# Overflow-tile path of the MoE dispatch: the gather's row index is finished on GpSimd in buffers of its own, ordered by engine drains

A Trainium2 kernel in raw Bass, reviewed for correctness before it was run.

## The reference

~~~python
import jax, jax.numpy as jnp
from jax import lax
import numpy as np
D_MODEL = 1024
BATCH = 1
SEQ = 512
DEPTH = 1
DEC_BATCH = 8
DEC_SEQ = 4
PAST_LEN = 4096
PAGE_SIZE = 128
D_RNN = D_MODEL
N_LRU_BLOCKS = 16
LRU_BLOCK = D_RNN // N_LRU_BLOCKS
LRU_CONV_W = 4
LRU_C = 8.0
D_CONV = D_MODEL
CONF_CONV_W = 31
N_EXPERTS = 16
N_GROUPS = 4
EXPERTS_PER_GROUP = N_EXPERTS // N_GROUPS
TOP_K = 2
D_EXPERT = D_MODEL // 2
N_IN = 2 * D_RNN + 2 * D_CONV + 2 * D_MODEL
SPLITS = [D_RNN, 2 * D_RNN, 2 * D_RNN + D_CONV, 2 * D_RNN + 2 * D_CONV, 2 * D_RNN + 2 * D_CONV + D_MODEL]
RMS_EPS = 1e-6
LN_EPS = 1e-5
kernel_name = 'hawk_conformer_moe_adaln_step'
def rmsnorm(x, g):
    xf = x.astype(jnp.float32)
    y = xf * lax.rsqrt(jnp.mean(xf * xf, axis=-1, keepdims=True) + RMS_EPS)
    return (y * g.astype(jnp.float32)).astype(x.dtype)
def layernorm(x, g, b):
    xf = x.astype(jnp.float32)
    mu = jnp.mean(xf, axis=-1, keepdims=True)
    xc = xf - mu
    var = jnp.mean(xc * xc, axis=-1, keepdims=True)
    y = xc * lax.rsqrt(var + LN_EPS) * g.astype(jnp.float32) + b.astype(jnp.float32)
    return y.astype(x.dtype)
def causal_dwconv(u, buf, w, b):
    width = w.shape[0]
    full = jnp.concatenate([buf.astype(u.dtype), u], axis=1)
    y = lax.conv_general_dilated(full, w[:, None, :].astype(u.dtype), window_strides=(1,),
                                 padding='VALID', dimension_numbers=('NWC', 'WIO', 'NWC'),
                                 feature_group_count=u.shape[-1])
    return y + b.astype(u.dtype), full[:, -(width - 1):]
def rg_lru(x, h0, start, wa, ba, wx, bx, lam):
    bsz, t_len, ch = x.shape
    f32 = jnp.float32
    xf = x.astype(f32)
    xb = xf.reshape(bsz, t_len, N_LRU_BLOCKS, LRU_BLOCK)
    r = jax.nn.sigmoid(jnp.einsum('bthi,hij->bthj', xb, wa.astype(f32)).reshape(bsz, t_len, ch) + ba.astype(f32))
    i = jax.nn.sigmoid(jnp.einsum('bthi,hij->bthj', xb, wx.astype(f32)).reshape(bsz, t_len, ch) + bx.astype(f32))
    log_a = -LRU_C * r * jax.nn.softplus(-lam.astype(f32))
    a = jnp.exp(log_a)
    mult = jnp.sqrt(-jnp.expm1(2.0 * log_a))
    reset = ((start + jnp.arange(t_len)) == 0)[None, :, None]
    a = jnp.where(reset, 0.0, a)
    mult = jnp.where(reset, 1.0, mult)
    bterm = mult * i * xf
    bterm = bterm.at[:, 0].add(a[:, 0] * h0.astype(f32))
    def comb(left, right):
        a1, b1 = left
        a2, b2 = right
        return a1 * a2, a2 * b1 + b2
    _, h = lax.associative_scan(comb, (a, bterm), axis=1)
    return h.astype(x.dtype), h[:, -1]
def moe(h, w_router, b_router, w_gate, w_up, w_down):
    bsz, t_len, d = h.shape
    hf = h.reshape(bsz * t_len, d)
    logits = hf.astype(jnp.float32) @ w_router.astype(jnp.float32) + b_router.astype(jnp.float32)
    probs = jax.nn.softmax(logits, axis=-1)
    grp_top, _ = lax.top_k(probs.reshape(-1, N_GROUPS, EXPERTS_PER_GROUP), TOP_K)
    grp = jnp.argmax(grp_top.sum(-1), axis=-1)
    in_grp = (jnp.arange(N_EXPERTS) // EXPERTS_PER_GROUP)[None, :] == grp[:, None]
    vals, idx = lax.top_k(jnp.where(in_grp, probs, -1.0), TOP_K)
    wts = vals / jnp.sum(vals, axis=-1, keepdims=True)
    combine = jnp.sum(jax.nn.one_hot(idx, N_EXPERTS, dtype=jnp.float32) * wts[..., None], axis=1)
    out = jnp.zeros(hf.shape, jnp.float32)
    for e in range(N_EXPERTS):
        ye = (jax.nn.silu(hf @ w_gate[e]) * (hf @ w_up[e])) @ w_down[e]
        out = out + combine[:, e:e + 1] * ye.astype(jnp.float32)
    return out.astype(h.dtype).reshape(bsz, t_len, d)
def layer(x, c, start, h0, lru_buf, conf_buf, w_ada, b_ada, g_mix, g_ffn, w_in, b_in,
          lru_conv_w, lru_conv_b, lru_wa, lru_ba, lru_wx, lru_bx, lru_lambda, w_lru_o,
          conf_conv_w, conf_conv_b, conf_ln_g, conf_ln_b, w_conf_o, w_out,
          w_router, b_router, w_gate, w_up, w_down):
    mod = jax.nn.silu(c) @ w_ada + b_ada
    sh1, sc1, gt1, sh2, sc2, gt2 = jnp.split(mod[:, None, :], 6, axis=-1)
    hm = rmsnorm(x, g_mix) * (1.0 + sc1) + sh1
    proj = hm @ w_in + b_in
    u_lru, gate_lru, conf_a, conf_b, bg_lru, bg_conf = jnp.split(proj, SPLITS, axis=-1)
    xc, new_lru_buf = causal_dwconv(u_lru, lru_buf, lru_conv_w, lru_conv_b)
    hseq, h_last = rg_lru(xc, h0, start, lru_wa, lru_ba, lru_wx, lru_bx, lru_lambda)
    out_a = (hseq * jax.nn.gelu(gate_lru)) @ w_lru_o
    glu = conf_a * jax.nn.sigmoid(conf_b)
    dc, new_conf_buf = causal_dwconv(glu, conf_buf, conf_conv_w, conf_conv_b)
    out_b = jax.nn.silu(layernorm(dc, conf_ln_g, conf_ln_b)) @ w_conf_o
    merged = jax.nn.sigmoid(bg_lru) * out_a + jax.nn.sigmoid(bg_conf) * out_b
    x = x + gt1 * (merged @ w_out)
    hf = rmsnorm(x, g_ffn) * (1.0 + sc2) + sh2
    x = x + gt2 * moe(hf, w_router, b_router, w_gate, w_up, w_down)
    return x, h_last, new_lru_buf, new_conf_buf
def setup_inputs(seed: int = 0) -> dict:
    key = jax.random.key(seed)
    ks = jax.random.split(key, 40)
    f32 = jnp.float32
    nrm = lambda k, s, sc: jax.random.normal(k, s, f32) * sc
    a0 = jax.random.uniform(ks[20], (DEPTH, D_RNN), f32, 0.9, 0.999)
    s = a0 ** (1.0 / LRU_C)
    lam = jnp.log(s) - jnp.log1p(-s)
    return {
        'x_prompt': nrm(ks[0], (BATCH, SEQ, D_MODEL), 1.0),
        'x_sample': nrm(ks[1], (DEC_BATCH, DEC_SEQ, D_MODEL), 1.0),
        'state_lru_h': nrm(ks[2], (DEPTH, DEC_BATCH, D_RNN), 0.5),
        'state_lru_conv': nrm(ks[3], (DEPTH, DEC_BATCH, LRU_CONV_W - 1, D_RNN), 1.0),
        'state_conf_conv': nrm(ks[4], (DEPTH, DEC_BATCH, CONF_CONV_W - 1, D_CONV), 1.0),
        'c_prompt': nrm(ks[5], (BATCH, D_MODEL), 1.0),
        'c_sample': nrm(ks[6], (DEC_BATCH, D_MODEL), 1.0),
        'w_ada': nrm(ks[7], (DEPTH, D_MODEL, 6 * D_MODEL), 0.5 * D_MODEL ** -0.5),
        'b_ada': nrm(ks[8], (DEPTH, 6 * D_MODEL), 0.02),
        'g_mix': 1.0 + nrm(ks[9], (DEPTH, D_MODEL), 0.05),
        'g_ffn': 1.0 + nrm(ks[10], (DEPTH, D_MODEL), 0.05),
        'w_in': nrm(ks[11], (DEPTH, D_MODEL, N_IN), D_MODEL ** -0.5),
        'b_in': nrm(ks[12], (DEPTH, N_IN), 0.02),
        'lru_conv_w': nrm(ks[13], (DEPTH, LRU_CONV_W, D_RNN), LRU_CONV_W ** -0.5),
        'lru_conv_b': nrm(ks[14], (DEPTH, D_RNN), 0.02),
        'lru_wa': nrm(ks[15], (DEPTH, N_LRU_BLOCKS, LRU_BLOCK, LRU_BLOCK), LRU_BLOCK ** -0.5),
        'lru_ba': nrm(ks[16], (DEPTH, D_RNN), 0.02),
        'lru_wx': nrm(ks[17], (DEPTH, N_LRU_BLOCKS, LRU_BLOCK, LRU_BLOCK), LRU_BLOCK ** -0.5),
        'lru_bx': nrm(ks[18], (DEPTH, D_RNN), 0.02),
        'lru_lambda': lam,
        'w_lru_o': nrm(ks[19], (DEPTH, D_RNN, D_MODEL), D_RNN ** -0.5),
        'conf_conv_w': nrm(ks[21], (DEPTH, CONF_CONV_W, D_CONV), CONF_CONV_W ** -0.5),
        'conf_conv_b': nrm(ks[22], (DEPTH, D_CONV), 0.02),
        'conf_ln_g': 1.0 + nrm(ks[23], (DEPTH, D_CONV), 0.05),
        'conf_ln_b': nrm(ks[24], (DEPTH, D_CONV), 0.02),
        'w_conf_o': nrm(ks[25], (DEPTH, D_CONV, D_MODEL), D_CONV ** -0.5),
        'w_out': nrm(ks[26], (DEPTH, D_MODEL, D_MODEL), D_MODEL ** -0.5),
        'w_router': nrm(ks[27], (D_MODEL, N_EXPERTS), D_MODEL ** -0.5),
        'b_router': nrm(ks[28], (N_EXPERTS,), 0.01),
        'w_gate': nrm(ks[29], (DEPTH, N_EXPERTS, D_MODEL, D_EXPERT), D_MODEL ** -0.5),
        'w_up': nrm(ks[30], (DEPTH, N_EXPERTS, D_MODEL, D_EXPERT), D_MODEL ** -0.5),
        'w_down': nrm(ks[31], (DEPTH, N_EXPERTS, D_EXPERT, D_MODEL), D_EXPERT ** -0.5),
        'g_final': 1.0 + nrm(ks[32], (D_MODEL,), 0.05),
    }
def reference(x_prompt, x_sample, state_lru_h, state_lru_conv, state_conf_conv, c_prompt, c_sample,
              w_ada, b_ada, g_mix, g_ffn, w_in, b_in, lru_conv_w, lru_conv_b, lru_wa, lru_ba,
              lru_wx, lru_bx, lru_lambda, w_lru_o, conf_conv_w, conf_conv_b, conf_ln_g, conf_ln_b,
              w_conf_o, w_out, w_router, b_router, w_gate, w_up, w_down, g_final):
    xp, xs = x_prompt, x_sample
    hp_list, lcp_list, ccp_list = [], [], []
    hs_list, lcs_list, ccs_list = [], [], []
    for l in range(DEPTH):
        lw = (w_ada[l], b_ada[l], g_mix[l], g_ffn[l], w_in[l], b_in[l], lru_conv_w[l], lru_conv_b[l],
              lru_wa[l], lru_ba[l], lru_wx[l], lru_bx[l], lru_lambda[l], w_lru_o[l],
              conf_conv_w[l], conf_conv_b[l], conf_ln_g[l], conf_ln_b[l], w_conf_o[l], w_out[l],
              w_router, b_router, w_gate[l], w_up[l], w_down[l])
        h0p = jnp.zeros((BATCH, D_RNN), jnp.float32)
        lbp = jnp.zeros((BATCH, LRU_CONV_W - 1, D_RNN), xp.dtype)
        cbp = jnp.zeros((BATCH, CONF_CONV_W - 1, D_CONV), xp.dtype)
        xp, hp, lcp, ccp = layer(xp, c_prompt, 0, h0p, lbp, cbp, *lw)
        xs, hs, lcs, ccs = layer(xs, c_sample, PAST_LEN, state_lru_h[l], state_lru_conv[l],
                                 state_conf_conv[l], *lw)
        hp_list.append(hp); lcp_list.append(lcp); ccp_list.append(ccp)
        hs_list.append(hs); lcs_list.append(lcs); ccs_list.append(ccs)
    y_prompt = rmsnorm(xp, g_final)
    y_sample = rmsnorm(xs, g_final)
    return (y_prompt, y_sample,
            jnp.stack(hp_list), jnp.stack(lcp_list), jnp.stack(ccp_list),
            jnp.stack(hs_list), jnp.stack(lcs_list), jnp.stack(ccs_list))
_drawn_inputs = setup_inputs
def setup_inputs(seed=0):
    import zlib
    import numpy as np
    out = dict(_drawn_inputs(seed))
    spreads = {}
    factors = {'lru_ba': 8.0, 'lru_bx': 6.71, 'conf_conv_b': 6.421, 'conf_ln_b': 8.0}
    for name, (base, spread) in spreads.items():
        noise = np.random.default_rng([zlib.crc32(name.encode()), seed]).standard_normal(out[name].shape)
        drawn = base * np.exp(spread * noise) if base else spread * noise
        out[name] = __import__('jax').numpy.asarray(drawn.astype(out[name].dtype))
    for name, factor in factors.items():
        out[name] = (out[name] * factor).astype(out[name].dtype)
    return out
~~~

## The kernel before

This version passed the check below.

Parts that the change does not touch are left out, as marked.

~~~python
from contextlib import ExitStack
import concourse.bass as bass
from concourse import mybir
F32 = mybir.dt.float32
BF16 = mybir.dt.bfloat16
I32 = mybir.dt.int32
ALU = mybir.AluOpType
ACT = mybir.ActivationFunctionType
AX = mybir.AxisListType.X
P = 128
D = 1024
KC = D // P
TP = 512
NS, TS = 8, 4
TSAMP = NS * TS
T = TP + TSAMP
HALF = T // 2
NSEQ = 1 + NS
TILES = [P, P, P, P, TSAMP]
NT = len(TILES)
GC = 4
GW = GC * P
W3, W30 = 3, 30
NE, NG, EG = 16, 4, 4
DE = D // 2
CAP = P
MORE = (T - 1) // P
MAX_OVER = 2 * T * 4 // (4 * P + 1)
RMS_EPS, LN_EPS = 1e-6, 1e-5
assert MORE == 4
R_LCONV, R_H0, R_CW, R_LW = 0, 24, 32, 63
R_CB, R_LNG, R_LNB, R_BA, R_BX, R_LAM, R_GMIX, R_LB, R_BIN = 67, 68, 69, 70, 71, 72, 73, 74, 75
NVEC = 81
G_U, G_GATE, G_CA, G_CB, G_BL, G_BC = 0, 2, 4, 6, 8, 10
# ... lines 35 to 43 left out
def build(nc, a):
    stream = weight_stream()
    NSTREAM = len(stream)
    RING = 3
    assert NSTREAM % RING == 0
    with ExitStack() as ctx:
        def sb(name, shape, dt=F32):
            return ctx.enter_context(nc.sbuf_tensor(name, shape, dt))
        def sem(name):
            return ctx.enter_context(nc.semaphore(name))
# ... lines 54 to 71 left out
        mod2 = carve(region_c, KC * T, (8 * GW,))
        dc = carve(region_c, 0, (KC, T))
        z = carve(region_c, KC * T, (KC, T))
        u = carve(region_c, 2 * KC * T, (KC, W3 + T))
        merged = carve(region_c, 2 * KC * T, (KC, T))
        hm = carve(region_b, 0, (KC, T))
        glu = carve(region_b, 4352, (KC, W30 + T))
        glu_s = region_b[:, 8944:8944 + KC * NS * (W30 + TS)].rearrange(
            "p (k s t) -> p k s t", k=KC, s=NS)
        sg = carve(region_b, 11120, (2, T))
        ln_mean = carve(region_b, 4352, (T,))
        ln_rstd = carve(region_b, 4352 + T, (T,))
        ln_sq = carve(region_b, 4352 + 2 * T, (2, T))
        x1 = carve(region_b, 4352, (NT, D))
        gt1_bc = carve(region_b, 0, (2, D))
        g2_bc = carve(region_b, 2 * D, (2, D))
        sh2_bc = carve(region_b, 9472, (2, D))
        vec = carve(region_d, 0, (D,))
        sconf = carve(region_d, D, (2, D))
        crow = carve(region_d, 3 * D, (D,))
        xc = carve(region_d, 0, (GC, T))
        tt = carve(region_d, GC * T, (GC, T))
        ii = carve(region_d, 2 * GC * T, (GC, T))
        rec = carve(region_d, 3 * GC * T, (GC, T))
        hf = carve(region_d, 0, (2, D))
        hft = carve(region_d, 2 * D, (2, KC, P))
        xg = carve(region_d, 0, (2, D))
        xgt = carve(region_d, 2 * D, (KC, P))
        act_g = carve(region_d, 3 * D, (DE,))
        act_t = carve(region_d, 3 * D + DE, (DE // P, P))
        yb = carve(region_d, 4 * D, (2, D))
        gt2_bc = carve(region_d, 6 * D, (2, D))
        last_h = carve(region_d, 0, (D,))
        prod = carve(region_e, 0, (TS, NS, 31))
        bg = carve(region_e, 0, (GC, T))
        u_s = region_e[:, 1728:2176].rearrange("p (k s t) -> p k s t", k=KC, s=NS)
        last_glu = carve(region_e, 0, (D,))
        last_u = carve(region_e, D, (D,))
        gffn_bc = carve(region_e, 0, (D,))
        gfin_bc = carve(region_e, D, (D,))
        ya = carve(ring_a, 0, (2, D))
        yc = carve(ring_a, 2 * D, (2, D))
        yo = carve(ring_a, 4 * D, (2, D))
        junk = carve(ring_a, 6 * D, (D,))
        regs = (ring_a, region_c)
        wg = [carve(r, 0, (KC, DE)) for r in regs]
        wu = [carve(r, 4096, (KC, DE)) for r in regs]
        wd = [carve(r, 8192, (DE // P, D)) for r in regs]
        ident = sb("ident", [P, P])
        ones = sb("ones", [P, P])
        tri = sb("tri", [P, P])
        rt = sb("rt", [P, KC, NVEC])
        sct = sb("sct", [P, KC, NSEQ])
        gate_w = [sb("wa_bd", [P, KC, P]), sb("wx_bd", [P, KC, P])]
        hlast = sb("hlast", [P, KC, 1 + TSAMP])
        modt = sb("modt", [P, 2 * KC, NSEQ])
        amod = sb("amod", [P, KC, NSEQ])
        sp4 = sb("sp4", [P, KC])
        spt = sb("spt", [P, 4, KC])
        ssq = sb("ssq", [P, NT])
        rstd = sb("rstd", [P, NT])
        nt1 = sb("nt1", [P, NT])
        eps_ln = sb("eps_ln", [P, 1])
        hst = sb("hst", [P, 2, GC * NS])
        iota_e = sb("iota_e", [P, NE])
        grp_e = sb("grp_e", [P, NE])
        iota_g = sb("iota_g", [P, NG])
        base_e = sb("base_e", [P, NE])
        slot_row = sb("slot_row", [P, P], BF16)
        tokid = sb("tokid", [P, NT, 2], BF16)
        valid = sb("valid", [P, NT])
        wr = sb("wr", [P, KC, NE])
        br = sb("br", [P, NE])
        zero_row = region_e[:, 0:D]
        iota_tmp = region_d[:, 8192:8192 + P].bitcast(I32)
        ps = ctx.enter_context(nc.psum_tensor("ps", [P, 8, 512], F32))
        mod_scr = nc.dram_tensor("mod_scr", (NSEQ, 6 * D), F32, kind="Internal").ap()
        hf_scr = nc.dram_tensor("hf_scr", (T, D), F32, kind="Internal").ap()
        y_scr = nc.dram_tensor("y_scr", ((NE + MAX_OVER) * CAP, D), F32, kind="Internal").ap()
        rb = region_b[:, 2 * D:2 * D + 8 * NT * NE].rearrange("p (j t e) -> p j t e", j=8, t=NT)
        lg, pr, m16, oh1, oh2, key, r6, r7 = (rb[:, j] for j in range(8))
        rank = lg
        rs = sb("rs", [P, 12, NT])
        gsb = region_b[:, 2 * D + 640:2 * D + 740].rearrange("p (j t g) -> p j t g", j=5, t=NT)
        selb = region_b[:, 2 * D + 740:2 * D + 820].rearrange("p (t e) -> p t e", t=NT)
        w12 = sb("w12", [P, 2, NT])
        slot_i = sb("slot_i", [P, 2, NT], I32)
        mb = region_e[:, 0:NT * P].bitcast(BF16).rearrange("p (s t r) -> p s t r", s=2, t=NT)
        idx_f = sb("idx_f", [P, 2, 2])
        idx_i = sb("idx_i", [P, NE], I32)
        cnt = sb("cnt", [P, NE])
        ovf = region_b[:, 3 * D:3 * D + NE * MORE].rearrange("p (e j) -> p e j", j=MORE)
        ovr = region_b[:, 3 * D + 64:3 * D + 64 + 3 * NE * MORE].rearrange("p (a c) -> p a c", a=3)
        ovi = sb("ovi", [P, NE * MORE])
        ovm = region_e[:, 0:2 * MAX_OVER * NE * MORE].rearrange("p (j k c) -> p j k c", j=2, k=MAX_OVER)
        ovk = sb("ovk", [P, MAX_OVER])
        ovt_f = sb("ovt_f", [P, 3, MAX_OVER])
        ovt = sb("ovt", [P, 1 + MAX_OVER], I32)
        ov4 = sb("ov4", [P, NE])
        ovkey = sb("ovkey", [P, NT])
        w_full = [sem(f"w_full{s}") for s in range(RING)]
        ada_ps = sem("ada_ps")
        crow_in = sem("crow_in")
        vec_in = sem("vec_in")
        sconf_in = sem("sconf_in")
        bd_in = sem("bd_in")
        bd_zero = sem("bd_zero")
        x_in = sem("x_in")
        bias_in = sem("bias_in")
        bias2_in = sem("bias2_in")
        ada_act = sem("ada_act")
        ssq_clear = sem("ssq_clear")
        x1_half = sem("x1_half")
        idx_cp = sem("idx_cp")
        ov_key = sem("ov_key")
        slot_ok = sem("slot_ok")
        y_clear = sem("y_clear")
        zero_ok = sem("zero_ok")
        consts = sem("consts")
        pool_step = sem("pool_step")
        dve_step = sem("dve_step")
        act_step = sem("act_step")
        csilu = sem("csilu")
        c_tr = sem("c_tr")
        sct_ok = sem("sct_ok")
        vec_tr = sem("vec_tr")
        rt_ok = sem("rt_ok")
        sconf_tr = sem("sconf_tr")
        sconf_ok = sem("sconf_ok")
        ada_ok = sem("ada_ok")
        modt_tr = sem("modt_tr")
        modt_ok = sem("modt_ok")
        xn_ok = sem("xn_ok")
        ssq_ok = sem("ssq_ok")
        rms_ask = sem("rms_ask")
        rms_sqrt = sem("rms_sqrt")
        rstd_ok = sem("rstd_ok")
        x_tr = sem("x_tr")
        hm_dve = sem("hm_dve")
        hm_act = sem("hm_act")
        pairs = sem("pairs")
        pair_act = sem("pair_act")
        pair_dve = sem("pair_dve")
        conv_new = sem("conv_new")
        prod_ok = sem("prod_ok")
        prod_used = sem("prod_used")
        conv_ok = sem("conv_ok")
        dc_ok = sem("dc_ok")
        us_ok = sem("us_ok")
        xc_ok = sem("xc_ok")
        sp_exp = sem("sp_exp")
        sp_ask = sem("sp_ask")
        sp_ok = sem("sp_ok")
        t_ok = sem("t_ok")
        i_ok = sem("i_ok")
        t_copied = sem("t_copied")
        sqrt_ok = sem("sqrt_ok")
        z_ok = sem("z_ok")
        last_tr = sem("last_tr")
        last_sb = sem("last_sb")
        mean_ok = sem("mean_ok")
        cent_ok = sem("cent_ok")
        sq_ok = sem("sq_ok")
        sq_used = sem("sq_used")
        sd_ok = sem("sd_ok")
        ln_ok = sem("ln_ok")
        sn_ok = sem("sn_ok")
        merged_ok = sem("merged_ok")
        mod_store = sem("mod_store")
        bc_in = sem("bc_in")
        x1_in = sem("x1_in")
        out_ps = sem("out_ps")
        x1_ok = sem("x1_ok")
        hf_dve = sem("hf_dve")
        hf_sum = sem("hf_sum")
        hf_store = [sem(f"hf_store{s}") for s in range(2)]
        hft_tr = sem("hft_tr")
        hft_act = sem("hft_act")
        hft_dve = sem("hft_dve")
        lg_ps = sem("lg_ps")
        lg_ok = sem("lg_ok")
# ... lines 253 to 349 left out
        LAST_DMAS = (1 + NS) + (1 + NS) + 2
        block = ctx.enter_context(nc.Block())
        @block.sync
        def _(sp):
# ... lines 354 to 425 left out
            def load_expert(e, s, used):
                for w, src, full, q in ((wg, a["w_gate"], wg_full, gate_ps), (wu, a["w_up"], wu_full, up_ps),
                                        (wd, a["w_down"], wd_full, y_ps)):
                    if used is not None:
                        sp.wait_ge(q, used)
                    sp.dma_start(w[s], src[0, bass.ds(e, 1)].rearrange("e (k p) n -> p (e k) n", p=P))\
                      .then_inc(full[s], 16)
            used(sp, NSTREAM - 2)
# ... lines 434 to 445 left out
            with sp.If(n_over > 0):
                with sp.Fori(0, n_over) as k:
                    e = sp.value_load(ovt[0:1, bass.ds(k, 1)], min_val=0, max_val=NE - 1)
                    sp.wait_ge(ov_st, k * 16)
                    for w, src in ((wg, a["w_gate"]), (wu, a["w_up"]), (wd, a["w_down"])):
                        sp.dma_start(w[0], src[0, bass.ds(e, 1)].rearrange("e (k p) n -> p (e k) n", p=P))\
                          .then_inc(ov_w, 16)
            with sp.Else():
# ... lines 454 to 463 left out
        def _(pool):
# ... lines 465 to 467 left out
            ch.do(g.memset(tri[:, :], 0.0))
            ch.wait()
            g.affine_select(out=ident[:, :], in_=ident[:, :], compare_op=ALU.not_equal, fill=1.0,
                            base=0, pattern=[[-1, P]], channel_multiplier=1).then_inc(consts, 1)
            g.affine_select(out=tri[:, :], in_=tri[:, :], compare_op=ALU.is_ge, fill=1.0,
                            base=0, pattern=[[-1, P]], channel_multiplier=1).then_inc(consts, 1)
            g.memset(ones[:, :], 1.0).then_inc(consts, 1)
            for w in gate_w:
                g.memset(w[:, :, :], 0.0).then_inc(bd_zero, 1)
            g.memset(zero_row, 0.0).then_inc(zero_ok, 1)
            def table(dst, pattern, n, cm=0, base=0):
                r = dst.shape[0]
                ch.link(g.iota(iota_tmp[0:r, 0:n], pattern=pattern, base=base, channel_multiplier=cm))
                ch.link(g.tensor_copy(dst, iota_tmp[0:r, 0:n]))
            table(iota_e[:, :], [[1, NE]], NE)
            table(grp_e[:, :], [[1, NG], [0, EG]], NE)
            table(iota_g[:, :], [[1, NG]], NG)
            table(base_e[:, :], [[CAP, NE]], NE)
            table(slot_row[:, :], [[1, P]], P)
            table(tokid[:, :, 0], [[0, NT]], NT, cm=1)
            table(tokid[:, :, 1], [[1, NT]], NT)
            table(ovi[:, :], [[1, NE * MORE]], NE * MORE)
            table(ovk[:, :], [[1, MAX_OVER]], MAX_OVER)
            table(ov4[:, :], [[MORE, NE]], NE)
            ch.link(g.memset(valid[:, :], 0.0))
            ch.link(g.memset(valid[:, 0:NT - 1], 1.0))
            ch.link(g.memset(valid[0:TSAMP, NT - 1:NT], 1.0))
            g.memset(eps_ln[:, :], LN_EPS).then_inc(consts, 1)
            pool.wait_ge(rt_ok, 1)
            for k in range(KC):
                g.tensor_copy(u_s[:, k, :, 0:W3], rt[:, k, R_LCONV:R_LCONV + NS * W3]
                              .rearrange("p (s j) -> p s j", j=W3)).then_inc(us_ok, 1)
            g.memset(u[:, :, 0:W3], 0.0).then_inc(us_ok, 1)
            g.memset(glu[:, :, 0:W30], 0.0).then_inc(conv_new, 1)
            pool.wait_ge(y_clear, 16)
            pool.wait_ge(sconf_ok, 4)
            for k in range(KC):
                pool.wait_ge(conv_ok, k + 1)
                ch.link(g.tensor_copy(glu_s[:, k, :, W30:], seqs(glu[:, k, W30 + TP:])))
                if k:
                    pool.wait_ge(prod_used, k)
                taps = rt[:, k, R_CW:R_CW + 31].unsqueeze(1).to_broadcast([P, NS, 31])
                for s in range(TS):
                    ins = g.tensor_tensor(prod[:, s], glu_s[:, k, :, s:s + 31], taps, ALU.mult)
                ins.then_inc(prod_ok, 1)
            pool.wait_ge(last_sb, 1)
            g.dma_start(a["ccp"][0, 0], last_glu[0:W30, :]).then_inc(last_out, 16)
            for s in range(NS):
                g.dma_start(a["ccs"][0, s, W30 - TS:, :], last_glu[W30 + TS * s:W30 + TS * (s + 1), :])\
                 .then_inc(last_out, 16)
            pool.wait_ge(last_sb, 2)
            g.dma_start(a["lcp"][0, 0], last_u[0:W3, :]).then_inc(last_out, 16)
            for s in range(NS):
                r = W3 + TS * (s + 1)
                g.dma_start(a["lcs"][0, s], last_u[r - W3:r, :]).then_inc(last_out, 16)
            pool.wait_ge(last_sb, 3)
            g.dma_start(a["hp"][0], last_h[0:1, :]).then_inc(last_out, 16)
            g.dma_start(a["hs"][0], last_h[TS:TS * NS + 1:TS, :]).then_inc(last_out, 16)
            for t in range(NT):
                n = TILES[t]
                pool.wait_ge(hf_dve, t + 1)
                if t == 0:
                    pool.wait_ge(bc_in, 16 * 10)
                g.tensor_tensor(hf[0:n, t % 2, :], hf[0:n, t % 2, :], sh2_bc[0:n, t // 4, :], ALU.add)\
                 .then_inc(hf_sum, 1)
                pool.wait_ge(hf_sum, t + 1)
                g.dma_start(hf_scr[t * P:t * P + n, :], hf[0:n, t % 2, :]).then_inc(hf_store[t % 2], 16)
            pool.wait_ge(hf_store[0], 16 * 3)
            pool.wait_ge(hf_store[1], 16 * 2)
            def gather(e, s):
                g.indirect_dma_start(out=xg[:, s, :], out_offset=None, in_=hf_scr,
                                     in_offset=bass.IndirectOffsetOnAxis(ap=idx_i[:, e:e + 1], axis=0))\
                 .then_inc(xg_full[s], 16)
            def store(e, s):
                g.dma_start(y_scr[e * CAP:(e + 1) * CAP, :], yb[0:CAP, s, :]).then_inc(y_store[s], 16)
            pool.wait_ge(lg_ps, NT)
            for e in range(NE + 2):
                if e < NE:
                    if e >= 2:
                        pool.wait_ge(xgt_ps, e - 1)
                    pool.wait_ge(idx_ok, e + 1)
                    gather(e, e % 2)
                if e >= 2:
                    pool.wait_ge(y_act, e - 1)
                    pool.wait_ge(y_dve, e - 1)
                    store(e - 2, e % 2)
            pool.wait_ge(y_store[0], 16 * (NE // 2))
            pool.wait_ge(y_store[1], 16 * (NE // 2))
            pool.wait_ge(ov_ok, 1)
            n_over = pool.value_load(ovt[0:1, MAX_OVER:MAX_OVER + 1], min_val=0, max_val=MAX_OVER)
            tiles_done = pool.alloc_register("tiles_done")
            pool.reg_mov(tiles_done, 0)
            with pool.If(n_over > 0):
                with pool.Fori(0, n_over) as k:
                    pool.wait_ge(ov_idx, k + 1)
                    pool.reg_add(tiles_done, tiles_done, 1)
                    g.indirect_dma_start(out=xg[:, 0, :], out_offset=None, in_=hf_scr,
                                         in_offset=bass.IndirectOffsetOnAxis(ap=idx_i[:, 0:1], axis=0))\
                     .then_inc(ov_x, 16)
                    pool.wait_ge(ov_dve, k * 4 + 4)
                    g.dma_start(y_scr[bass.ds((k + NE) * CAP, CAP), :], yb[0:CAP, 0, :]).then_inc(ov_st, 16)
                    pool.wait_ge(ov_st, k * 16 + 16)
            with pool.Else():
                pool.nop()
            pool.wait_ge(slot_ok, 2)
            for t in range(NT):
                n = TILES[t]
                if t >= 2:
                    pool.wait_ge(fin_dve, t - 1)
                for j, dst in enumerate((ya, yc)):
                    g.indirect_dma_start(out=dst[0:n, t % 2, :], out_offset=None, in_=y_scr,
                                         in_offset=bass.IndirectOffsetOnAxis(ap=slot_i[0:n, j, t:t + 1], axis=0))\
                     .then_inc(y_in[t % 2], 16)
        @block.scalar
        def _(act):
            s_ = nc.scalar
            ch = Chain(act, act_step)
            act.wait_ge(crow_in, 32)
            s_.activation(crow[0:NSEQ, :], crow[0:NSEQ, :], ACT.Silu).then_inc(csilu, 1)
            act.wait_ge(x_in, 16 * NT)
            junk1 = region_d[:, 4 * D:5 * D]
            act.wait_ge(ssq_clear, 1)
            for t in range(NT):
                n = TILES[t]
                s_.activation(junk1[0:n, :], xt[0:n, t, :], ACT.Square, accum_out=ssq[0:n, t:t + 1]).then_inc(ssq_ok, 1)
                act.wait_ge(ssq_ok, t + 1)
            act.wait_ge(sct_ok, 1)
            act.wait_ge(sp_ask, 1)
            s_.activation(spt[:, 1, :], spt[:, 0, :], ACT.Exp, scale=-1.0).then_inc(sp_exp, 1)
            act.wait_ge(rms_ask, 1)
            s_.activation(nt1[:, :], ssq[:, :], ACT.Sqrt).then_inc(rms_sqrt, 1)
            act.wait_ge(rstd_ok, 1)
            for t in range(NT):
                n = TILES[t]
                s_.activation(xt[0:n, t, :], xt[0:n, t, :], ACT.Copy, scale=rstd[0:n, t:t + 1]).then_inc(xn_ok, 1)
            act.wait_ge(modt_ok, 1)
            for t in range(NT - 1):
                act.wait_ge(x_tr, t + 1)
                for k in range(4, KC):
                    ins = s_.activation(hm[:, k, t * P:(t + 1) * P], ps[:, 5 + 2 * (t % 2), (k - 4) * P:(k - 3) * P],
                                        ACT.Identity, bias=modt[:, k, 0:1], scale=amod[:, k, 0:1])
                ins.then_inc(hm_act, 1)
            count = {"sg": 0, "sq": 0}
            def drain(n):
                kind, g, m = work[n]
                act.wait_ge(pairs, n + 1)
                if kind == "in":
                    k = (g % 2) * GC + m
                    bias = rt[:, k, R_BIN + g // 2:R_BIN + g // 2 + 1]
                    if g in (G_CA, G_CA + 1):
                        ins = s_.activation(two(glu[:, k, W30:]), pair(n), ACT.Identity, bias=bias)
                    elif g in (G_CB, G_CB + 1):
                        if k >= 2:
                            act.wait_ge(conv_ok, k - 1)
                        ins = s_.activation(two(sg[:, k % 2, :]), pair(n), ACT.Sigmoid, bias=bias)
                    elif g in (G_U, G_U + 1):
                        ins = s_.activation(two(u[:, k, W3:]), pair(n), ACT.Identity, bias=bias)
                    elif g in (G_GATE, G_GATE + 1):
                        ins = s_.activation(two(z[:, k, :]), pair(n), ACT.Gelu_apprx_tanh, bias=bias)
                    else:
                        if m == 0 and g == G_BL + 1:
                            act.wait_ge(merged_ok, GC)
                        elif m == 0 and g != G_BC:
                            act.wait_ge(pair_dve, GC if g == G_BC + 1 else 2 * GC)
                        elif m == 0:
                            act.wait_ge(last_out, 16 * (2 + 2 * NS))
                        ins = s_.activation(two(bg[:, m, :]), pair(n), ACT.Sigmoid, bias=bias)
                elif kind == "r":
                    k = g * GC + m
                    ins = s_.activation(two(tt[:, m, :]), pair(n), ACT.Sigmoid, bias=rt[:, k, R_BA:R_BA + 1])
                elif kind == "i":
                    k = g * GC + m
                    ins = s_.activation(two(ii[:, m, :]), pair(n), ACT.Sigmoid, bias=rt[:, k, R_BX:R_BX + 1])
                elif kind == "mean":
                    act.wait_ge(last_tr, 1)
                    ins = s_.activation(two(ln_mean), pair(n), ACT.Copy, scale=1.0 / D)
                elif kind == "var":
                    ins = s_.activation(two(ln_rstd), pair(n), ACT.Sqrt, bias=eps_ln[:, :], scale=1.0 / D)
                ins.then_inc(pair_act, 1)
            def squares():
                act.wait_ge(cent_ok, 1)
                for k in range(KC):
                    if k >= 2:
                        act.wait_ge(sq_used, k - 1)
                    s_.activation(ln_sq[:, k % 2, :], dc[:, k, :], ACT.Square).then_inc(sq_ok, 1)
            act.wait_ge(consts, 4)
            for n in range(len(work)):
                if not by_act[n]:
# ... lines 656 to 665 left out
                if (kind, g, m) == ("in", G_BC, 0):
                    act.wait_ge(ln_ok, 1)
                    for k in range(KC):
                        s_.activation(dc[:, k, :], dc[:, k, :], ACT.Silu, bias=rt[:, k, R_LNB:R_LNB + 1],
                                      scale=rt[:, k, R_LNG:R_LNG + 1]).then_inc(sn_ok, 1)
                drain(n)
                if kind == "i" and m == GC - 1:
                    act.wait_ge(sp_ok, 1)
# ... lines 674 to 997 left out
        def _(dve):
# ... lines 999 to 1278 left out
            def row_masks(e, s):
                for t in range(NT):
                    ins = v.tensor_scalar(mb[:, s, t, :], slot_row[:, :], key[:, t, bass.ds(e, 1)], None, ALU.is_equal)
                ins.then_inc(mb_ok, 1)
            def row_index(e, s):
                dve.wait_ge(idx_ps, e + 1)
                v.tensor_copy(idx_f[:, s, :], ps[:, 6 + s, 256:258]).then_inc(idx_cp, 1)
                dve.wait_ge(idx_cp, e + 1)
                v.scalar_tensor_tensor(idx_i[:, bass.ds(e, 1)], idx_f[:, s, 1:2], float(P), idx_f[:, s, 0:1],
                                       ALU.mult, ALU.add).then_inc(idx_ok, 1)
            row_masks(0, 0)
            with dve.Fori(0, NE // 2 - 1) as i:
                for s in range(2):
                    row_masks(i * 2 + s + 1, 1 - s)
                    row_index(i * 2 + s, s)
            row_masks(NE - 1, 1)
            row_index(NE - 2, 0)
            row_index(NE - 1, 1)
            def xgt_half(e):
                dve.wait_ge(xgt_ps, e + 1)
                v.tensor_copy(xgt[:, 0:4, :], ps[:, 2, :].rearrange("p (k c) -> p k c", k=4)).then_inc(xgt_dve, 1)
            def hidden(e):
                dve.wait_ge(up_ps, e + 1)
                dve.wait_ge(silu_ok, e + 1)
                v.tensor_tensor(act_g, act_g, ps[:, 1, :], ALU.mult).then_inc(h_ok, 1)
            def y_half(e, s, stored=None):
                dve.wait_ge(y_ps, e + 1)
                if stored is not None:
                    dve.wait_ge(y_store[s], stored)
                v.tensor_copy(yb[:, s, 0:DE], ps[:, 5, :]).then_inc(y_dve, 1)
            xgt_half(0)
            hidden(0)
            xgt_half(1)
            hidden(1)
            y_half(0, 0)
            xgt_half(2)
            hidden(2)
            y_half(1, 1)
            xgt_half(3)
            for j in range(MORE):
                ch.do(v.tensor_scalar(ovf[:, :, j], cnt[:, :], float(CAP * (j + 1)), None, ALU.is_gt))
            ch.wait()
            flags = ovf[:, :, :].rearrange("p e j -> p (e j)")
            ch.link(v.memset(ovr[:, 0, :], 1.0))
            ch.link(v.tensor_tensor_scan(ovr[:, 1, :], ovr[:, 0, :], flags, 0.0, ALU.mult, ALU.add))
            ch.link(v.tensor_copy(ovt[:, MAX_OVER:MAX_OVER + 1], ovr[:, 1, NE * MORE - 1:NE * MORE]))
            ch.link(v.tensor_tensor(ovr[:, 0, :], ovr[:, 1, :], flags, ALU.mult))
            ch.link(v.tensor_scalar(ovr[:, 0, :], ovr[:, 0, :], -1.0, None, ALU.add))
            big, small = [P, MAX_OVER, NE * MORE], [P, MAX_OVER, NE]
            ch.link(v.tensor_tensor(ovm[:, 0], ovr[:, 0, :].unsqueeze(1).to_broadcast(big),
                                    ovk[:, :].unsqueeze(2).to_broadcast(big), ALU.is_equal))
            ch.link(v.tensor_tensor(ovm[:, 1], ovm[:, 0], ovi[:, :].unsqueeze(1).to_broadcast(big), ALU.mult))
            code, first, exp_ = (ovt_f[:, j, :] for j in range(3))
            ch.link(v.tensor_reduce(code, ovm[:, 1], AX, ALU.add))
            ch.link(v.tensor_tensor(ovm[:, 1, :, 0:NE], code.unsqueeze(2).to_broadcast(small),
                                    ov4[:, :].unsqueeze(1).to_broadcast(small), ALU.is_ge))
            ch.link(v.tensor_reduce(exp_, ovm[:, 1, :, 0:NE], AX, ALU.add))
            ch.link(v.tensor_scalar(exp_, exp_, -1.0, None, ALU.add))
            ch.link(v.scalar_tensor_tensor(first, exp_, -float(MORE), code, ALU.mult, ALU.add))
            ch.link(v.tensor_scalar(first, first, float(CAP), float(CAP), ALU.mult, ALU.add))
            v.tensor_copy(ovt[:, 0:MAX_OVER], exp_).then_inc(ov_ok, 1)
            start, step_ = ovr[:, 1, :].rearrange("p (e j) -> p e j", j=MORE), ovr[:, 2, :].rearrange("p (e j) -> p e j", j=MORE)
            ch.link(v.tensor_scalar(ovr[:, 1, :], ovr[:, 1, :], float(CAP), float(CAP * (NE - 1)), ALU.mult, ALU.add))
            for j in range(MORE):
                ch.do(v.tensor_scalar(start[:, :, j], start[:, :, j], -float(CAP * (j + 1)), None, ALU.add))
            ch.wait()
            ch.do(v.tensor_tensor(step_[:, :, 0], start[:, :, 0], base_e[:, :], ALU.subtract))
            for j in range(1, MORE):
                ch.do(v.tensor_tensor(step_[:, :, j], start[:, :, j], start[:, :, j - 1], ALU.subtract))
            ch.link(v.tensor_tensor(r6, rank, row16(base_e), ALU.add))
            for j in range(MORE):
                ch.link(v.tensor_scalar(r7, rank, float(CAP * (j + 1)), None, ALU.is_ge))
                ch.link(v.tensor_tensor(r7, r7, step_[:, :, j].unsqueeze(1).to_broadcast([P, NT, NE]), ALU.mult))
                ch.link(v.tensor_tensor(r6, r6, r7, ALU.add))
            for j, oh in enumerate((oh1, oh2)):
                ch.link(v.tensor_tensor(r7, oh, r6, ALU.mult))
                ch.link(v.tensor_reduce(r[8], r7, AX, ALU.add))
                v.tensor_copy(slot_i[:, j, :], r[8]).then_inc(slot_ok, 1)
                dve.wait_ge(slot_ok, j + 1)
            with dve.Fori(1, NE // 2 - 1) as i:
                for s in range(2):
                    e = i * 2 + 1 + s
                    hidden(e)
                    y_half(e - 1, s, i * 16)
                    xgt_half(e + 1)
            hidden(NE - 1)
            y_half(NE - 2, 0, 16 * (NE // 2 - 1))
            y_half(NE - 1, 1, 16 * (NE // 2 - 1))
            dve.wait_ge(ov_ok, 1)
            n_over = dve.value_load(ovt[0:1, MAX_OVER:MAX_OVER + 1], min_val=0, max_val=MAX_OVER)
            with dve.If(n_over > 0):
                with dve.Fori(0, n_over) as k:
                    e = dve.value_load(ovt[0:1, bass.ds(k, 1)], min_val=0, max_val=NE - 1)
                    v.tensor_scalar(ovkey[:, :], key[:, :, bass.ds(e, 1)].rearrange("p t o -> p (t o)"),
                                    ovt_f[:, 1, bass.ds(k, 1)], None, ALU.subtract).then_inc(ov_key, 1)
                    dve.wait_ge(ov_key, k + 1)
                    for t in range(NT):
                        ins = v.tensor_scalar(mb[:, 0, t, :], slot_row[:, :], ovkey[:, t:t + 1], None, ALU.is_equal)
                    ins.then_inc(mb_ok, 1)
                    dve.wait_ge(ov_pe, k * 5 + 1)
                    v.tensor_copy(idx_f[:, 0, :], ps[:, 7, 0:2]).then_inc(idx_cp, 1)
                    dve.wait_ge(idx_cp, k + NE + 1)
                    v.scalar_tensor_tensor(idx_i[:, 0:1], idx_f[:, 0, 1:2], float(P), idx_f[:, 0, 0:1],
                                           ALU.mult, ALU.add).then_inc(ov_idx, 1)
                    dve.wait_ge(ov_pe, k * 5 + 2)
                    v.tensor_copy(xgt[:, :, :], ps[:, 2:4, :].rearrange("p b (k c) -> p (b k) c", k=4)).then_inc(ov_dve, 1)
                    dve.wait_ge(ov_pe, k * 5 + 3)
                    dve.wait_ge(ov_act, k + 1)
                    v.tensor_tensor(act_g, act_g, ps[:, 1, :], ALU.mult).then_inc(ov_dve, 1)
                    dve.wait_ge(ov_pe, k * 5 + 4)
                    v.tensor_copy(act_t, ps[:, 4, :].rearrange("p (k c) -> p k c", k=DE // P)).then_inc(ov_dve, 1)
                    dve.wait_ge(ov_pe, k * 5 + 5)
                    v.tensor_copy(yb[:, 0, :].rearrange("p (h n) -> p h n", h=2), ps[:, 5:7, :]).then_inc(ov_dve, 1)
            with dve.Else():
                dve.nop()
            def finish(t):
                n = TILES[t]
                dve.wait_ge(fin_act, t + 1)
                v.tensor_scalar(ssq[0:n, t:t + 1], ssq[0:n, t:t + 1], 1.0 / D, RMS_EPS, ALU.mult, ALU.add)\
                 .then_inc(rms_ask, 1)
                dve.wait_ge(rms_sqrt, NT + t + 2)
                ch.link(newton(n, t, t + 1))
                if t >= 2:
                    dve.wait_ge(y_out[t % 2], 16 * (t // 2))
                v.scalar_tensor_tensor(yo[0:n, t % 2, :], x1[0:n, t, :], rstd[0:n, t:t + 1], gfin_bc[0:n, :],
                                       ALU.mult, ALU.mult).then_inc(fin_ok, 1)
            for t in range(NT):
                n = TILES[t]
                y1, y2_, xr = ya[0:n, t % 2, :], yc[0:n, t % 2, :], x1[0:n, t, :]
                dve.wait_ge(y_in[t % 2], 32 * (t // 2 + 1))
                ch.link(v.tensor_scalar(y1, y1, w12[0:n, 0, t:t + 1], None, ALU.mult))
                ch.link(v.scalar_tensor_tensor(y1, y2_, w12[0:n, 1, t:t + 1], y1, ALU.mult, ALU.add))
                ch.link(v.tensor_tensor(y1, y1, gt2_bc[0:n, t // 4, :], ALU.mult))
                v.tensor_tensor(xr, xr, y1, ALU.add).then_inc(fin_dve, 1)
                if t:
                    finish(t - 1)
            finish(NT - 1)
_INS = ['x_prompt', 'x_sample', 'state_lru_h', 'state_lru_conv', 'state_conf_conv', 'c_prompt', 'c_sample',
        'w_ada', 'b_ada', 'g_mix', 'g_ffn', 'w_in', 'b_in', 'lru_conv_w', 'lru_conv_b', 'lru_wa', 'lru_ba',
        'lru_wx', 'lru_bx', 'lru_lambda', 'w_lru_o', 'conf_conv_w', 'conf_conv_b', 'conf_ln_g', 'conf_ln_b',
        'w_conf_o', 'w_out', 'w_router', 'b_router', 'w_gate', 'w_up', 'w_down', 'g_final']
_OUTS = [('yp', (1, 512, 1024)), ('ys', (8, 4, 1024)), ('hp', (1, 1, 1024)), ('lcp', (1, 1, 3, 1024)),
         ('ccp', (1, 1, 30, 1024)), ('hs', (1, 8, 1024)), ('lcs', (1, 8, 3, 1024)), ('ccs', (1, 8, 30, 1024))]
def kernel(**inputs):
    import numpy as _np
    import concourse.bacc as _bacc
    from concourse.bass_utils import run_bass_kernel_spmd as _run
    nc = _bacc.Bacc("TRN2", target_bir_lowering=False, num_devices=1)
    arrays, aps = {}, {}
    for name in _INS:
        x = _np.ascontiguousarray(inputs[name])
        arrays[f"in_{name}"] = x
        aps[name] = nc.dram_tensor(f"in_{name}", x.shape, mybir.dt.from_np(x.dtype), kind="ExternalInput").ap()
    for name, shape in _OUTS:
        aps[name] = nc.dram_tensor(f"out_{name}", shape, F32, kind="ExternalOutput").ap()
    build(nc, aps)
    r = _run(nc, [arrays], core_ids=[0])
    return tuple(r.results[0][f"out_{name}"] for name, _ in _OUTS)
~~~

## The change

For each overflow tile, the Vector engine now leaves the token row index as fp32 in `idx_vf` and no longer writes integers over column 0 of `idx_i`. GpSimd takes that value, adds the zero entry of the `ovk` table, converts the result to int32 in `idx_ov`, and uses it as the offset of the indirect gather. The dependent GpSimd steps are separated by `pool.drain()`, so no extra semaphore is needed. The unused `tiles_done` register is removed.

~~~diff
--- before.py
+++ after.py
@@ -158,8 +158,11 @@
         slot_i = sb("slot_i", [P, 2, NT], I32)
         mb = region_e[:, 0:NT * P].bitcast(BF16).rearrange("p (s t r) -> p s t r", s=2, t=NT)
         idx_f = sb("idx_f", [P, 2, 2])
         idx_i = sb("idx_i", [P, NE], I32)
+        idx_vf = sb("idx_vf", [P, 1])
+        idx_vg = sb("idx_vg", [P, 1])
+        idx_ov = sb("idx_ov", [P, 1], I32)
         cnt = sb("cnt", [P, NE])
         ovf = region_b[:, 3 * D:3 * D + NE * MORE].rearrange("p (e j) -> p e j", j=MORE)
         ovr = region_b[:, 3 * D + 64:3 * D + 64 + 3 * NE * MORE].rearrange("p (a c) -> p a c", a=3)
         ovi = sb("ovi", [P, NE * MORE])
@@ -554,16 +557,17 @@
             pool.wait_ge(y_store[0], 16 * (NE // 2))
             pool.wait_ge(y_store[1], 16 * (NE // 2))
             pool.wait_ge(ov_ok, 1)
             n_over = pool.value_load(ovt[0:1, MAX_OVER:MAX_OVER + 1], min_val=0, max_val=MAX_OVER)
-            tiles_done = pool.alloc_register("tiles_done")
-            pool.reg_mov(tiles_done, 0)
             with pool.If(n_over > 0):
                 with pool.Fori(0, n_over) as k:
                     pool.wait_ge(ov_idx, k + 1)
-                    pool.reg_add(tiles_done, tiles_done, 1)
+                    g.tensor_tensor(idx_vg[:, :], idx_vf[:, :], ovk[:, 0:1], ALU.add)
+                    pool.drain()
+                    g.tensor_copy(idx_ov[:, :], idx_vg[:, :])
+                    pool.drain()
                     g.indirect_dma_start(out=xg[:, 0, :], out_offset=None, in_=hf_scr,
-                                         in_offset=bass.IndirectOffsetOnAxis(ap=idx_i[:, 0:1], axis=0))\
+                                         in_offset=bass.IndirectOffsetOnAxis(ap=idx_ov[:, :], axis=0))\
                      .then_inc(ov_x, 16)
                     pool.wait_ge(ov_dve, k * 4 + 4)
                     g.dma_start(y_scr[bass.ds((k + NE) * CAP, CAP), :], yb[0:CAP, 0, :]).then_inc(ov_st, 16)
                     pool.wait_ge(ov_st, k * 16 + 16)
@@ -1377,9 +1381,9 @@
                     ins.then_inc(mb_ok, 1)
                     dve.wait_ge(ov_pe, k * 5 + 1)
                     v.tensor_copy(idx_f[:, 0, :], ps[:, 7, 0:2]).then_inc(idx_cp, 1)
                     dve.wait_ge(idx_cp, k + NE + 1)
-                    v.scalar_tensor_tensor(idx_i[:, 0:1], idx_f[:, 0, 1:2], float(P), idx_f[:, 0, 0:1],
+                    v.scalar_tensor_tensor(idx_vf[:, :], idx_f[:, 0, 1:2], float(P), idx_f[:, 0, 0:1],
                                            ALU.mult, ALU.add).then_inc(ov_idx, 1)
                     dve.wait_ge(ov_pe, k * 5 + 2)
                     v.tensor_copy(xgt[:, :, :], ps[:, 2:4, :].rearrange("p b (k c) -> p (b k) c", k=4)).then_inc(ov_dve, 1)
                     dve.wait_ge(ov_pe, k * 5 + 3)
~~~

## The check

The check is the build for the chip, then a run in the instruction-level simulator with its race detector on. The run must end, and the outputs must be finite and agree with the reference within bounds. The ways it can end:

A. it passes
B. a data race: two accesses to the same memory (SBUF, PSUM or DRAM) that nothing orders, a PSUM bank conflict among them
C. a semaphore race: a wait that different increments can meet, or an increment or clear that is not ordered with a wait and can change what the wait sees
D. deadlock or hang: instructions wait on each other for ever, whether the build finds the cycle, the simulator stops, or the run times out
E. NaN or inf turns up in an output or on the way
F. wrong values: finite, but they differ from the reference by more than the check allows
G. a read of memory that was never written or still holds another tile's data, or an access out of bounds
H. the build refuses the kernel: no space, an operand or instruction that the hardware rules do not allow, or a check of the builder such as low-precision accumulation
I. the chip stops the program with an error

## The review, before the run

Only the `n_over > 0` branches of the Pool and Vector programs change, plus three `[P, 1]` tensors and the removed `tiles_done` register. The review follows one overflow trip k and then the next.

**`idx_vf`, Vector to Pool.** The writer is `v.scalar_tensor_tensor(idx_vf[:, :], ...)`, which increments `ov_idx` on its own completion. The reader stands behind `pool.wait_ge(ov_idx, k + 1)`. There is one increment per trip and no other in the text shown, so trip k waits for exactly k+1. Safe.

**`idx_vf`, reuse.** Vector's write in trip k+1 must follow Pool's read in trip k.
- Pool's add is followed by a drain, the copy, a second drain and then the gather, which increments `ov_x`.
- The PE can transpose `xg` only after `ov_x`. Vector waits `ov_pe >= k*5+2` and later values before it leaves trip k.
- The PE code is not shown. The version before already needed the same chain for `xg` and `idx_i`, and it passed.

**`idx_vg` and `idx_ov` within a trip.** This is the new kind of ordering. `g.tensor_tensor(idx_vg...)`, `pool.drain()`, `g.tensor_copy(idx_ov...)`, `pool.drain()`, then the indirect DMA. Elsewhere the kernel uses `ch.link` for such steps.
- Program order alone would not be enough. The Trainium skill's PSUM page says that a drain waits for the engine to go fully idle, unlike a nop.
- One drain stands at each dependence: add to copy, and copy to the DMA's read of its offsets.
- Both Pool operations read and write the same partitions, so no Q7 core reads what another core wrote until the DMA. By then the drain has covered all cores.
- The remaining doubt is whether the race detector credits a drain as a semaphore wait is credited. This place deserves the least trust.

**`idx_ov`, reuse.** The copy of trip k+1 must not overwrite offsets still being read by the gather of trip k. Pool waits `ov_dve >= k*4+4` and `ov_st >= k*16+16` before the next trip. The first `ov_dve` increment of the trip depends on `ov_pe` and so on the finished gather. Safe.

**Counts.** `ov_dve` still receives four increments per trip: the `xgt` copy, the product, `act_t` and `yb`. `ov_idx`, `ov_x`, `ov_st`, `idx_cp` and `mb_ok` keep their increments and waits. A drain increments nothing and waits only for Pool's own earlier work, all of which can finish. No new cycle appears.

**Values.** `ovk` is fp32 and filled by `table(ovk[:, :], [[1, MAX_OVER]], MAX_OVER)` with base 0, so column 0 is 0 on every partition. That table was completed through `ch.link` long before. Row indices lie below 544, so they are exact in fp32 and the conversion to int32 is exact under any rounding. Unfilled slots give 0, a valid row of `hf_scr`.

**Initialisation and shapes.** `idx_vf`, `idx_vg` and `idx_ov` are written on all 128 partitions before each is read. `idx_ov[:, :]` is `[P, 1]` int32, as `idx_i[:, 0:1]` was. No read of column 0 of `idx_i` on the overflow path remains in the text shown.

**Build.** Fp32 add and copy on SBUF are ordinary GpSimd operations, and `table` already casts with `g.tensor_copy` in the other direction. The carved regions and small tensors visible add up to about 206 KiB per partition, against about 208 KiB usable. The new tensors add 12 bytes, or 96 if each is padded to 32. That is tight, and lines 54 to 71 are hidden, but it should fit. `tiles_done` has no other use in the text shown.

**Reach.** Mean load is 1088/16 = 68 rows against CAP 128. The shared prompt shift `sh2` skews the router, so an expert above 128 is plausible and the branch may well run. If it does not run, only the build matters.

Chances: A 0.80, B 0.10, C 0.01, D 0.02, E 0.005, F 0.015, G 0.01, H 0.035, I 0.005.

Forecast: A

## The result

The version passed the check.

## An earlier try

An earlier version of this change was refused by the build:

~~~text
AssertionError: tensor_tensor on nc.gpsimd: max on dt.int32 tiles is rejected by neuron-cc (NCC_EBIR039 "Integer operation max with dtype int32 not supported on Pool engine"): the neuron-cc build used here keeps 32-bit integer compares, max and min on the Vector engine by policy (the compiler back end's canOpExecuteOnPool), not for want of a Pool datapath; use nc.vector.tensor_tensor, and revisit this check if neuron-cc changes that policy
  line 1434, in kernel: build(nc, aps)
  line 464, in build: @block.gpsimd
  line 562, in _: g.tensor_tensor(idx_ov[:, :], idx_i[:, 0:1], idx_i[:, 0:1], ALU.max)
~~~

From that version to this one:

~~~diff
--- before.py
+++ after.py
@@ -153,18 +153,20 @@
         rank = lg
         rs = sb("rs", [P, 12, NT])
         gsb = region_b[:, 2 * D + 640:2 * D + 740].rearrange("p (j t g) -> p j t g", j=5, t=NT)
         selb = region_b[:, 2 * D + 740:2 * D + 820].rearrange("p (t e) -> p t e", t=NT)
         w12 = sb("w12", [P, 2, NT])
         slot_i = sb("slot_i", [P, 2, NT], I32)
         mb = region_e[:, 0:NT * P].bitcast(BF16).rearrange("p (s t r) -> p s t r", s=2, t=NT)
         idx_f = sb("idx_f", [P, 2, 2])
         idx_i = sb("idx_i", [P, NE], I32)
+        idx_vf = sb("idx_vf", [P, 1])
+        idx_vg = sb("idx_vg", [P, 1])
         idx_ov = sb("idx_ov", [P, 1], I32)
         cnt = sb("cnt", [P, NE])
         ovf = region_b[:, 3 * D:3 * D + NE * MORE].rearrange("p (e j) -> p e j", j=MORE)
         ovr = region_b[:, 3 * D + 64:3 * D + 64 + 3 * NE * MORE].rearrange("p (a c) -> p a c", a=3)
         ovi = sb("ovi", [P, NE * MORE])
         ovm = region_e[:, 0:2 * MAX_OVER * NE * MORE].rearrange("p (j k c) -> p j k c", j=2, k=MAX_OVER)
         ovk = sb("ovk", [P, MAX_OVER])
         ovt_f = sb("ovt_f", [P, 3, MAX_OVER])
         ovt = sb("ovt", [P, 1 + MAX_OVER], I32)
@@ -553,19 +555,21 @@
                     pool.wait_ge(y_dve, e - 1)
                     store(e - 2, e % 2)
             pool.wait_ge(y_store[0], 16 * (NE // 2))
             pool.wait_ge(y_store[1], 16 * (NE // 2))
             pool.wait_ge(ov_ok, 1)
             n_over = pool.value_load(ovt[0:1, MAX_OVER:MAX_OVER + 1], min_val=0, max_val=MAX_OVER)
             with pool.If(n_over > 0):
                 with pool.Fori(0, n_over) as k:
                     pool.wait_ge(ov_idx, k + 1)
-                    g.tensor_tensor(idx_ov[:, :], idx_i[:, 0:1], idx_i[:, 0:1], ALU.max)
+                    g.tensor_tensor(idx_vg[:, :], idx_vf[:, :], ovk[:, 0:1], ALU.add)
+                    pool.drain()
+                    g.tensor_copy(idx_ov[:, :], idx_vg[:, :])
                     pool.drain()
                     g.indirect_dma_start(out=xg[:, 0, :], out_offset=None, in_=hf_scr,
                                          in_offset=bass.IndirectOffsetOnAxis(ap=idx_ov[:, :], axis=0))\
                      .then_inc(ov_x, 16)
                     pool.wait_ge(ov_dve, k * 4 + 4)
                     g.dma_start(y_scr[bass.ds((k + NE) * CAP, CAP), :], yb[0:CAP, 0, :]).then_inc(ov_st, 16)
                     pool.wait_ge(ov_st, k * 16 + 16)
             with pool.Else():
                 pool.nop()
@@ -1372,19 +1376,19 @@
                     v.tensor_scalar(ovkey[:, :], key[:, :, bass.ds(e, 1)].rearrange("p t o -> p (t o)"),
                                     ovt_f[:, 1, bass.ds(k, 1)], None, ALU.subtract).then_inc(ov_key, 1)
                     dve.wait_ge(ov_key, k + 1)
                     for t in range(NT):
                         ins = v.tensor_scalar(mb[:, 0, t, :], slot_row[:, :], ovkey[:, t:t + 1], None, ALU.is_equal)
                     ins.then_inc(mb_ok, 1)
                     dve.wait_ge(ov_pe, k * 5 + 1)
                     v.tensor_copy(idx_f[:, 0, :], ps[:, 7, 0:2]).then_inc(idx_cp, 1)
                     dve.wait_ge(idx_cp, k + NE + 1)
-                    v.scalar_tensor_tensor(idx_i[:, 0:1], idx_f[:, 0, 1:2], float(P), idx_f[:, 0, 0:1],
+                    v.scalar_tensor_tensor(idx_vf[:, :], idx_f[:, 0, 1:2], float(P), idx_f[:, 0, 0:1],
                                            ALU.mult, ALU.add).then_inc(ov_idx, 1)
                     dve.wait_ge(ov_pe, k * 5 + 2)
                     v.tensor_copy(xgt[:, :, :], ps[:, 2:4, :].rearrange("p b (k c) -> p (b k) c", k=4)).then_inc(ov_dve, 1)
                     dve.wait_ge(ov_pe, k * 5 + 3)
                     dve.wait_ge(ov_act, k + 1)
                     v.tensor_tensor(act_g, act_g, ps[:, 1, :], ALU.mult).then_inc(ov_dve, 1)
                     dve.wait_ge(ov_pe, k * 5 + 4)
                     v.tensor_copy(act_t, ps[:, 4, :].rearrange("p (k c) -> p k c", k=DE // P)).then_inc(ov_dve, 1)
                     dve.wait_ge(ov_pe, k * 5 + 5)
~~~

## Which parts matter

Each of these was run through the same check:

- the change without its part at lines 558 to 559 (from `tiles_done = pool.alloc_register("tiles_done")`) of the kernel before: passed the check

## Why

**What the runs decide.** The version passed, so the build accepts it. The earlier try was refused for `g.tensor_tensor(idx_ov[:, :], idx_i[:, 0:1], idx_i[:, 0:1], ALU.max)`: the builder rejects an int32 `max` on GpSimd. The passing version does its arithmetic in fp32 on `idx_vf` and `idx_vg`, and on the row-index path of an overflow tile only `g.tensor_copy(idx_ov[:, :], idx_vg[:, :])` produces int32. The version that kept the two `tiles_done` lines also passed, so removing that unused register has no bearing on the result.

**`idx_vf` from Vector to Pool.** The `scalar_tensor_tensor` that writes it carries `.then_inc(ov_idx, 1)`. Pool reads it behind `pool.wait_ge(ov_idx, k + 1)`. There is one increment per trip, so trip k needs k+1. Putting the increment on the preceding copy into `idx_f` would have let Pool read too early (not run).

**The chain inside Pool.** The add, the copy and the gather depend on each other in turn, and one `pool.drain()` stands at each dependence. The Trainium skill's PSUM page says that a drain waits for the engine to go fully idle, unlike a nop.

The second drain carries the most weight. The Trainium skill's "GPSIMD Engine Reference" warns that consecutive Pool instructions are no barrier between the Q7 cores. It also says that a pair of cores generates the descriptors of a Pool-issued DMA, while `idx_ov` is written by all eight cores, 16 partitions each. Without that drain, no wait or drain would stand between the copy and the gather's read of its offsets (not run).

**Reuse in the next trip.**
- `idx_vg`: its reader, the copy, is finished at the second drain, long before the next trip's add.
- `idx_ov`: Pool passes `pool.wait_ge(ov_dve, k * 4 + 4)` and `pool.wait_ge(ov_st, k * 16 + 16)` before it loops. Vector raises `ov_dve` four times per trip. The first of these follows `dve.wait_ge(ov_pe, k * 5 + 2)`, before the copy into `xgt`, which needs the gathered rows.
- `idx_vf`: Vector passes that same `ov_pe` wait and the later ones before it writes again, and Pool's read precedes the gather.

The link from `ov_x` to `ov_pe` lies in PE lines left out above. The version before relied on the same link for `idx_i[:, 0:1]` and `xg`.

**Numbers.** `table(ovk[:, :], [[1, MAX_OVER]], MAX_OVER)` has base 0 and no partition multiplier, so `ovk[:, 0:1]` is 0 on every partition. The largest row is 4·128 + 31 = 543, exact in fp32 and unchanged by the conversion to int32. Adding `ovk[:, 1:2]` instead would move every gathered row by one (not run).

**Not settled.** No run shows whether `n_over` was above 0. `MAX_OVER` is 4352 // 513 = 8, so at most eight trips are possible and none may have run. If none ran, the pass shows that the build accepts the branch, but not that the simulator and its race detector accept the drains in action. No version of this add, copy and gather chain without one of its drains was run.

## On a chip

On a chip it remains open whether `pool.drain()` makes all eight cores' writes to `idx_ov` visible to the cores that read the gather's offsets. The rule cited under Why says that a drain waits for full idleness, but nothing shown measures this sequence of Pool instruction, drain and indirect DMA.

## The review in hindsight

The forecast of A was right. The step that decided it was matching each dependence inside Pool with a drain and each reuse across trips with a wait: "One drain stands at each dependence: add to copy, and copy to the DMA's read of its offsets." The counts for `ov_idx` and `ov_dve` and the zero in `ovk` column 0 were worked out from code lines and hold.

One step was right but thinly supported. For the conversion from fp32 to int32 the review cited `table`, which "already casts with `g.tensor_copy` in the other direction"; that does not show that the builder takes this direction. The refusal message of the earlier try names 32-bit integer compares, max and min and says nothing of converting copies, so it does not settle the point either. The pass closes it.

The doubt about whether the race detector credits a drain was fairly raised, and the pass closes it only if the overflow branch ran.

## What to carry to other kernels

When a step moves to GpSimd, check the operation together with its dtype: the build here refused an int32 `max`, while an fp32 add followed by a converting copy was accepted. Between Pool instructions that depend on each other, and before a Pool-issued DMA that reads offsets they wrote, look for a completion wait, or at least a drain, because program order alone is not enough; that a drain alone is enough on a chip was not measured here. For code inside a runtime branch, ask whether the check's inputs take the branch before reading a pass as proof of its ordering.
